# A change to a kernel

A Trainium2 kernel in raw Bass. Each change is traced through the code before it is run; then its result is given, and at the end why.

## The inputs

From the reference program:

~~~python
D_MODEL = 1024
BATCH = 1
SEQ = 512
DEPTH = 2
HEAD_DIM = 64
SB_HEADS = 8
SWA_HEADS = 8
SWA_KV_HEADS = 2
SWA_GROUP = SWA_HEADS // SWA_KV_HEADS
WINDOW = 128
BLOCK = 128
D_FF = 4 * D_MODEL
ROPE_THETA = 10000.0
EPS = 1e-6
NEG = -1e30
SB_W = SB_HEADS * HEAD_DIM
SWA_Q_W = SWA_HEADS * HEAD_DIM
SWA_KV_W = SWA_KV_HEADS * HEAD_DIM
MIX_W = SB_W + SWA_Q_W
IN_W = 3 * SB_W + SWA_Q_W + 2 * SWA_KV_W
kernel_name = "hybrid_stickbreak_swa_sink_block"
_drawn_inputs = setup_inputs
def setup_inputs(seed: int = 0) -> dict:
    key = jax.random.key(seed)
    ks = jax.random.split(key, 12)
    f32 = jnp.float32
    x = jax.random.normal(ks[0], (BATCH, SEQ, D_MODEL), f32)
    positions = jnp.arange(SEQ, dtype=jnp.int32)
    attn_norm = 1.0 + 0.02 * jax.random.normal(ks[1], (DEPTH, D_MODEL), f32)
    w_in = jax.random.normal(ks[2], (DEPTH, D_MODEL, IN_W), f32) * D_MODEL ** -0.5
    sb_norm = 1.0 + 0.02 * jax.random.normal(ks[3], (DEPTH, SB_W), f32)
    swa_norm = 1.0 + 0.02 * jax.random.normal(ks[4], (DEPTH, SWA_Q_W), f32)
    sinks = 0.5 * jax.random.normal(ks[5], (DEPTH, SWA_HEADS), f32)
    w_out = jax.random.normal(ks[6], (DEPTH, MIX_W, D_MODEL), f32) * MIX_W ** -0.5
    mlp_norm = 1.0 + 0.02 * jax.random.normal(ks[7], (DEPTH, D_MODEL), f32)
    w_up = jax.random.normal(ks[8], (DEPTH, D_MODEL, D_FF), f32) * D_MODEL ** -0.5
    w_down = jax.random.normal(ks[9], (DEPTH, D_FF, D_MODEL), f32) * D_FF ** -0.5
    final_norm = 1.0 + 0.02 * jax.random.normal(ks[10], (D_MODEL,), f32)
    return {"x": x, "positions": positions, "attn_norm": attn_norm, "w_in": w_in,
            "sb_norm": sb_norm, "swa_norm": swa_norm, "sinks": sinks, "w_out": w_out,
            "mlp_norm": mlp_norm, "w_up": w_up, "w_down": w_down, "final_norm": final_norm}
def setup_inputs(seed=0):
    import zlib
    import numpy as np
    out = dict(_drawn_inputs(seed))
    spreads = {}
    factors = {'sb_norm': 4.692,
     'swa_norm': 4.351,
     'sinks': 6.128,
     'mlp_norm': 2.934,
     'final_norm': 2.931}
    for name, (base, spread) in spreads.items():
        noise = np.random.default_rng([zlib.crc32(name.encode()), seed]).standard_normal(out[name].shape)
        drawn = base * np.exp(spread * noise) if base else spread * noise
        out[name] = jnp.asarray(drawn.astype(out[name].dtype))
    for name, factor in factors.items():
        out[name] = (out[name] * factor).astype(out[name].dtype)
    return out
~~~

## The kernel

This version passes the check below. Parts that the changes do not touch are left out, as marked.

~~~python
from contextlib import ExitStack
import numpy as np
import concourse.bass as bass
from concourse import mybir
F32 = mybir.dt.float32
F32R = mybir.dt.float32r
I32 = mybir.dt.int32
ALU = mybir.AluOpType
ACT = mybir.ActivationFunctionType
AX = mybir.AxisListType
P = 128
DM = 1024
T = 512
DEPTH = 2
DH = 64
SB_HEADS, SWA_HEADS, KV_HEADS = 8, 8, 2
SB_W, SWA_W = SB_HEADS * DH, SWA_HEADS * DH
PAIRS = SB_HEADS // 2
D_FF = 4 * DM
EPS = 1e-6
NEG = -1e30
THETA = 10000.0
KC = DM // P
NB = T // P
SCALE = DH ** -0.5
IN_TILES = 18
OUT_PACKS = KC // 2
QUARTERS = 4
SWA_OUT, SB_OUT = IN_TILES, IN_TILES + OUT_PACKS
MLP_AT = IN_TILES + 2 * OUT_PACKS
PACKS = MLP_AT + QUARTERS * 2 * KC
SPLIT_SLOTS = 4
RAW_SLOTS = 2
AHEAD = SPLIT_SLOTS - 1
GAINS = KC + KC + KC
SWA_TILE = IN_TILES
SB_TILE = SWA_TILE + KC
MLP_TILE = SB_TILE + KC
CLOSING = (KC - 2, KC - 1)
STORES = [[(0, c) for c in range(0, KC, 2)] + [(1, 0), (1, 4)], [(1, 2), (1, 6)]]
HALF = T // 2
DENSE = MLP_TILE + QUARTERS * 2 * KC
TILES_0 = [
    ("sbk", 0), ("sbq", 0), ("swq", 0), ("swq", 1), ("sbv", 0), ("swk", 0), ("swv", 0), ("sbq", 1),
    ("sbk", 1), ("swq", 2), ("swq", 3), ("sbv", 1), ("sbk", 2), ("sbq", 2), ("sbk", 3), ("sbv", 2),
    ("sbq", 3), ("sbv", 3),
]
TILES_1 = [
    ("sbq", 0), ("swq", 0), ("swk", 0), ("swq", 1), ("sbv", 0), ("sbk", 0), ("swv", 0), ("sbq", 1),
    ("sbk", 1), ("swq", 2), ("swq", 3), ("sbk", 2), ("sbv", 1), ("sbq", 2), ("sbk", 3), ("sbv", 2),
    ("sbv", 3), ("sbq", 3),
]
COLUMN_BLOCK = {"sbq": 0, "sbk": 4, "sbv": 8, "swq": 12, "swk": 16, "swv": 17}
Z_AT = {0: 0, 1: 512, 3: 896, 2: 1024}
Z_LEN = {j: T - P * j for j in range(NB)}
Z_ALL = sum(Z_LEN.values())
LAST_HEAD = SB_HEADS - 1
PIECE_BLOCKS = ((1, 2, 3), (0,))
PIECE_SUMS = [sorted(((j, jj) for j in blocks for jj in range(j, NB)), key=lambda pair: pair[1]) for blocks in PIECE_BLOCKS]
PIECE_LAST = (2, 0)
PIECE_COLUMNS = (slice(Z_AT[1], Z_ALL), slice(0, Z_AT[1]))
PIECES = 2 * SB_HEADS
# ... lines 63 to 105 left out
    def __init__(self, tiles, order):
        self.tiles = tiles
        self.tile_of = {kind: t for t, kind in enumerate(tiles)}
        self.steps = [(word.rstrip("0123456789"), int(word.lstrip("ABCDEFGHKLMNOPQRSTUVWX")))
                      for word in order.split()]
        self.w_use = self.numbered("WS", "WT", "NA", "NW", "NS")
        self.w_norm = {"attention": self.w_use["NA", 0], "swa": self.w_use["NW", 0], "sb": self.w_use["NS", 0],
                       "mlp": len(self.w_use)}
        self.o_use = self.numbered("BA", "WA")
        self.th_use, self.tl_use, self.vl_use = self.numbered("TH"), self.numbered("TL"), self.numbered("VL")
        self.vt_use, self.re_use = self.numbered("VT"), self.numbered("RE")
        self.scaled = self.numbered("TE", "RA")
    def numbered(self, *kinds):
        return {s: n for n, s in enumerate(x for x in self.steps if x[0] in kinds)}
PLANS = [Plan(TILES_0, ORDER_0), Plan(TILES_1, ORDER_1)]
W_USES = len(PLANS[0].w_use) + 1
O_USES = len(PLANS[0].o_use)
QK_TILES, V_TILES = len(PLANS[0].th_use), len(PLANS[0].vl_use)
ROPE_TILES = len(PLANS[0].re_use)
SCALES = len(PLANS[0].scaled)
SWA_STEPS = SWA_HEADS // 4 * NB
SWA_CHUNKS = SWA_HEADS // 2
NORMS = {"attention": 0, "swa": 1, "sb": 2, "mlp": 3}
assert all(p.w_norm["attention"] < p.w_norm["swa"] < p.w_norm["sb"] for p in PLANS)
CREDIT = SPLIT_SLOTS
SPLIT_AT = {0: (MLP_AT - 1, MLP_AT), 2: (MLP_AT + 1,), 4: (MLP_AT + 2,)}
ADDS = KC - 1
START, PASSES = 0, 2 * DEPTH
FULL_AT = [0] + [KC + ADDS * k for k in range(PASSES)]
ADDED_AT = [0, 0]
for k in range(1, PASSES):
    ADDED_AT.append(ADDED_AT[-1] + (ADDS if k % 2 else ADDS - 1))
TWO_PI = 2 * np.pi
ROUND = 1.5 * 2.0 ** 23
PI_BELOW = 3.1415925
def pieces(value, bits, n):
    out = []
    for _ in range(n):
        unit = 2.0 ** (np.floor(np.log2(abs(value))) - bits + 1)
        out.append(float(np.round(value / unit) * unit))
        value -= out[-1]
    return out
TWO_PI_PARTS = pieces(TWO_PI, 12, 3)
def slot_of(p):
    return p % SPLIT_SLOTS
def last_tile(p):
    if p < 0:
        return p
    if p < IN_TILES:
        return p
    if p < MLP_AT:
        return SWA_TILE + 2 * (p - SWA_OUT) + 1
    return MLP_TILE + p - MLP_AT
def free_after(p):
    return last_tile(p - SPLIT_SLOTS)
def build(nc, x_in, positions, weights, gains_in, sinks_in, inv_freq_in, out):
    with ExitStack() as ctx:
        def sb(name, shape, dtype=F32):
            return ctx.enter_context(nc.sbuf_tensor(name, shape, dtype))
        def sem(name):
            return ctx.enter_context(nc.semaphore(name))
        Z3 = ctx.enter_context(nc.psum_tensor("Z", [P, 3, T], F32))
        O = ctx.enter_context(nc.psum_tensor("O", [P, T], F32))
        DW = ctx.enter_context(nc.psum_tensor("DW", [P, 4, T], F32))
        D, W = DW[:, 0:2, :], DW[:, 2:4, :]
        z_main = Z3[:, :, :].rearrange("p a b -> p (a b)")[:, 0:Z_ALL]
        z_last = DW[:, 1:4, :].rearrange("p a b -> p (a b)")[:, 0:Z_ALL]
        Z = [z_last if n == LAST_HEAD else z_main for n in range(SB_HEADS)]
# ... lines 174 to 195 left out
        rms_a = sb("rms_a", [P, T])
# ... lines 197 to 229 left out
        def v_part(kind, j, f):
            heads = vsw[:, :, :, :] if kind == "swv" else vst[:, j % 2]
            return heads.rearrange("p j a d -> p (j a) d")[:, :, f * DH:(f + 1) * DH]
        def qk_part(kind, j, f):
            return {"swq": qsw[:, j % 2, f]}[kind]
        def head(a):
            return slice(a * DH, (a + 1) * DH)
        def gain_of(l, i):
            return gains[:, l * GAINS + i:l * GAINS + i + 1]
        work0, work1 = work[:, 0, 0:T], work[:, 0, T:2 * T]
        count, turns, theta = Z3[:, 0, :], cos[:, :], sin[:, :]
        sq_w = rms_w[:, :].rearrange("p (s i t) -> p s i t", s=2, i=2)
        scratch = {"swa": (flat_probs[:, 0:T], flat_probs[:, T:2 * T])}
        posi = work[:, 1, 2 * P:2 * P + T].bitcast(I32)
        first_half = [slice(0, KC // 2), slice(KC // 2, KC)]
        columns = [slice(h * HALF, (h + 1) * HALF) for h in range(2)]
        closing_bank = [[D[:, (MLP_TILE + KC + d + 1) % 2, 0:HALF] for d in CLOSING],
                        [Z3[:, i, 0:HALF] for i in range(2)]]
        raw_in = [sem(f"raw_in{i}") for i in range(RAW_SLOTS)]
        x_loaded = [sem(f"x_loaded{c}") for c in range(KC)]
        positions_loaded, sinks_loaded, gains_loaded, out_stored = map(sem, (
            "positions_loaded", "sinks_loaded", "gains_loaded", "out_stored"))
        raw_half, w_half_hi, w_half, gained = map(sem, ("raw_half", "w_half_hi", "w_half", "gained"))
        tile_done, half_done, vt_done, w_full, z_full, zx_full, o_full = map(sem, (
            "tile_done", "half_done", "vt_done", "w_full", "z_full", "zx_full", "o_full"))
        (w_hi, kf_hi, v_hi, sb_ln, sb_hi, z_drained, sb_ahi, swa_exp, pt_hi, o_moved, n_ln, n_exp, mw_hi, mb_hi, x_hi,
         sq_full, mlp_relu, mlp_hi, trig, kf_moved, swa_sq) = map(sem, (
             "w_hi", "kf_hi", "v_hi", "sb_ln", "sb_hi", "z_drained", "sb_ahi", "swa_exp", "pt_hi", "o_moved",
             "n_ln", "n_exp", "mw_hi", "mb_hi", "x_hi", "sq_full", "mlp_relu", "mlp_hi", "trig", "kf_moved", "swa_sq"))
        (d_drained, scaled, qk_ready, v_ready, w_drained, sb_sp, sb_split, swa_max, swa_rcp, pt_ready,
         o_drained, swa_o, sb_o, mw_norm, mw_ready, mb_ready, x_full, xa_ready, xm_ready, mlp_sq, u_ready, angle,
         start_summed, y_ready) = map(sem, (
             "d_drained", "scaled", "qk_ready", "v_ready", "w_drained", "sb_sp", "sb_split",
             "swa_max", "swa_rcp", "pt_ready", "o_drained", "swa_o", "sb_o", "mw_norm", "mw_ready", "mb_ready",
             "x_full", "xa_ready", "xm_ready", "mlp_sq", "u_ready", "angle",
             "start_summed", "y_ready"))
        (w_ready, sb_alo, masks, sq_added, start_added, swa_p, swa_summed, turned_sin) = map(sem, (
            "w_ready", "sb_alo", "masks", "sq_added", "start_added", "swa_p", "swa_summed", "turned_sin"))
        x_dram = x_in.rearrange("(c p) t -> p c t", p=P)
        out_dram = out.rearrange("(c p) t -> p c t", p=P)
        block = ctx.enter_context(nc.Block())
        @block.sync
        def _(sp_):
            sp_.dma_start(raw[:, 0, first_half[0]], weights[0][:, 0:KC // 2 * P]).then_inc(raw_half, 16)
            sp_.dma_start(x[:, 1], x_dram[:, 1]).then_inc(x_loaded[1], 16)
            sp_.dma_start(raw[:, 0, first_half[1]], weights[0][:, KC // 2 * P:]).then_inc(raw_in[0], 16)
            for c in range(3, KC):
                sp_.dma_start(x[:, c], x_dram[:, c]).then_inc(x_loaded[c], 16)
            sp_.dma_start(raw[:, 1], weights[1]).then_inc(raw_in[1], 16)
            sp_.dma_start(posi, positions.partition_broadcast(P)).then_inc(positions_loaded, 16)
            sp_.dma_start(inv_freq[:, :], inv_freq_in).then_inc(positions_loaded, 16)
            sp_.dma_start(sinks[:, :], sinks_in.partition_broadcast(P)).then_inc(sinks_loaded, 16)
            def load(at, n):
                sp_.wait_ge(w_ready, at + n + 1)
                sp_.dma_start(raw[:, n % RAW_SLOTS], weights[bass.ds(at + n + RAW_SLOTS, 1)].rearrange(
                    "a p k -> p (a k)")).then_inc(raw_in[n % RAW_SLOTS], 16)
            for n in range(AHEAD):
                sp_.wait_ge(w_ready, n + 1)
                sp_.dma_start(raw[:, n % RAW_SLOTS], weights[n + RAW_SLOTS]).then_inc(raw_in[n % RAW_SLOTS], 16)
            for l, plan in enumerate(PLANS):
                for step, n in plan.steps:
                    if step == "CL":
                        load(l * PACKS, n)
                last = l == DEPTH - 1
                with sp_.Fori(MLP_AT // 2 - 1, PACKS // 2 - 2 if last else (PACKS + AHEAD - 1) // 2) as i:
                    for n in (1, 2):
                        load(l * PACKS + i * RAW_SLOTS, n)
                if last:
                    load(l * PACKS, PACKS - AHEAD)
            for n in range(RAW_SLOTS):
                sp_.wait_ge(raw_in[n], PACKS // 2 * DEPTH * 16)
            for h, c in STORES[0]:
                sp_.wait_ge(y_ready, h * KC + c + 2)
                sp_.dma_start(out_dram[:, c:c + 2, columns[h]], x[:, c:c + 2, columns[h]]).then_inc(out_stored, 16)
            sp_.wait_ge(out_stored, 16 * KC)
        @block.tensor
        def _(pe):
            def products(slot, bank, rhs, chunks, at0, first, last, ready=None):
                for i, c in enumerate(chunks):
                    if ready is not None:
                        ready(c)
                    k, start, stop = at0 + i, first and i == 0, last and i == len(chunks) - 1
                    pe.matmul(bank, w[:, slot, 0, k], rhs[:, 0, c], start=start, stop=False)
                    pe.matmul(bank, w[:, slot, 0, k], rhs[:, 1, c], start=False, stop=False)
                    mm = pe.matmul(bank, w[:, slot, 1, k], rhs[:, 0, c], start=False, stop=stop)
                return mm
            def take(l, p, tile, q=0):
                pe.wait_ge(w_ready, l * PACKS + q * 2 * KC + p + 1)
                pe.wait_ge(d_drained, l * DENSE + q * 2 * KC + tile + 1)
            def add_norm(squares, start, stop):
                return pe.matmul(W[:, 0, :], minus_one[:, :].bitcast(F32), squares, start=start, stop=stop)
            def norm_sum(k):
                pe.wait_ge(sq_added, ADDED_AT[k] + ADDS - 1)
                add_norm(acc[:, 0, :], True, False)
                pe.wait_ge(sq_full, FULL_AT[k] + ADDS)
                add_norm(sq[1], False, True).then_inc(w_full, 1)
            pe.sem_inc(tile_done, CREDIT)
            for l, plan in enumerate(PLANS):
                for step, n in plan.steps:
                    if step == "T":
                        def ready(i):
                            pe.wait_ge(xa_ready, l * KC + i + 1)
                        if l == 0 and n == 0:
                            pe.wait_ge(w_half, 1)
                        else:
                            pe.wait_ge(w_ready, l * PACKS + n + 1)
                        if n < 2 or n > 5:
                            pe.wait_ge(d_drained, l * DENSE + n + 1)
# ... lines 338 to 340 left out
                    elif step == "U":
                        def ready(i):
                            pe.wait_ge(xa_ready, l * KC + i + 1)
                        if l == 0 and n == 0:
                            pe.wait_ge(w_ready, 1)
                        products(slot_of(l * PACKS + n), tile_bank[n], xa, range(KC // 2, KC), KC // 2, False, True,
                                 ready if n == 0 else None).then_inc(tile_done, 1)
                    elif step == "NP":
                        pe.wait_ge(masks, 5)
                        pe.wait_ge(w_drained, 1)
                        pe.wait_ge(start_added, 1)
# ... lines 352 to 361 left out
                    elif step == "NW":
                        pe.wait_ge(swa_summed, l * SWA_STEPS + SWA_STEPS)
                        pe.wait_ge(w_drained, l * W_USES + plan.w_norm["swa"] + 1)
                        add_norm(acc[:, 0, :], True, True).then_inc(w_full, 1)
# ... lines 366 to 390 left out
                    elif step == "WT":
                        b = n % NB
                        pe.wait_ge(swa_p, l * SWA_STEPS + n + 1)
                        pe.wait_ge(w_drained, l * W_USES + plan.w_use[step, n] + 1)
                        for kb in (0, 1) if b else (1,):
# ... lines 396 to 453 left out
                    elif step == "BA":
                        pe.wait_ge(sb_alo, l * PIECES + 2 * n + 2)
                        pe.wait_ge(o_drained, l * O_USES + plan.o_use[step, n] + 1)
                        if n % 2 == 0:
# ... lines 458 to 477 left out
                    def ready(i):
                        pe.wait_ge(mb_ready, l * PAIRS + i + 1)
# ... lines 480 to 487 left out
                        def ready(i):
                            pe.wait_ge(xm_ready, l * KC + i + 1)
# ... lines 490 to 498 left out
                        def ready(i):
                            pe.wait_ge(u_ready, l * QUARTERS * KC + q * KC + i + 1)
# ... lines 501 to 512 left out
            def closing_products(h, i):
                p = MLP_AT + KC + CLOSING[i]
                slot = slot_of((DEPTH - 1) * PACKS + p)
                if h == 0:
                    take(DEPTH - 1, p, MLP_TILE + KC + CLOSING[i], QUARTERS - 1)
                for k in range(KC):
                    for a, b in ((0, 0), (0, 1), (1, 0)):
                        mm = pe.matmul(closing_bank[h][i], w[:, slot, a, k], u[:, b, k, columns[h]],
                                       start=k == a == b == 0, stop=k == KC - 1 and a == 1)
                mm.then_inc(half_done, 1)
            def closing_norm(h):
                sums = W[:, h, columns[h]]
                pe.wait_ge(w_drained, DEPTH * W_USES + 1)
                pe.wait_ge(sq_added, ADDED_AT[PASSES] + ADDS - len(CLOSING))
                pe.matmul(sums, minus_one[:, :].bitcast(F32), acc[:, 0, columns[h]], start=True, stop=False)
                for i, d in enumerate(CLOSING):
                    pe.wait_ge(sq_full, FULL_AT[PASSES] + ADDS - len(CLOSING) + 2 * h + i + 1)
                    mm = pe.matmul(sums, minus_one[:, :].bitcast(F32), sq[d % 2][:, columns[h]], start=False, stop=i == 1)
                mm.then_inc(w_full, 1)
# ... lines 532 to 538 left out
        def _(act):
            def split(l, p, q=0):
                n = q * 2 * KC + p
                at_layer = p % PACKS
                free = free_after(at_layer) + (DENSE if p >= PACKS else q * 2 * KC)
                act.wait_ge(raw_in[p % 2], l * (PACKS // 2 * 16) + q * (KC * 16) + (p // 2 + 1) * 16)
                act.wait_ge(tile_done, l * DENSE + free + 1 + CREDIT)
                act.activation(w[:, slot_of(l * PACKS + p), 0], raw[:, p % 2], ACT.Identity).then_inc(w_hi, 1)
            def norm_exp(use, width, dst, sums=W[:, 0, :]):
                act.wait_ge(w_full, use + 1)
                act.activation(dst, sums, ACT.Ln, scale=-1.0 / width, bias=eps[:, :]).then_inc(n_ln, 1)
                act.drain()
                act.activation(dst, dst, ACT.Exp, scale=-0.5).then_inc(n_exp, 1)
            def chunk_hi(dst, count, c, gain):
                act.wait_ge(x_full, count + 1)
                act.activation(dst[:, 0, c], x[:, c], ACT.Identity, scale=gain).then_inc(x_hi, 1)
            def chunk_square(k, c):
                if c == 0:
                    act.activation(acc[:, 0], x[:, c], ACT.Square)
                else:
                    act.wait_ge(sq_added, ADDED_AT[k] + max(c - 2, 0))
                    act.activation(sq[c % 2], x[:, c], ACT.Square).then_inc(sq_full, 1)
# ... lines 561 to 563 left out
            def first_split(p):
                act.wait_ge(raw_in[p % 2], (p // 2 + 1) * 16)
                act.activation(w[:, slot_of(p), 0], raw[:, p % 2], ACT.Identity).then_inc(w_hi, 1)
            def half_split(h):
                at = first_half[h]
                act.activation(w[:, 0, 0, at], raw[:, 0, at], ACT.Identity).then_inc(w_half_hi if h == 0 else w_hi, 1)
            def first_square(c):
                act.activation(sq_start[c], x[:, c], ACT.Square).then_inc(sq_full, 1)
# ... lines 572 to 586 left out
            for l, plan in enumerate(PLANS):
                for step, n in plan.steps:
                    if step == "CH":
                        split(l, n)
                    elif step == "SN":
                        act.preload_act_table_set("trig_and_small")
                        act.wait_ge(angle, 1)
                        act.activation(sin[:, :], sin[:, :], ACT.Sin)
                        act.activation(cos[:, :], cos[:, :], ACT.Sin).then_inc(trig, 1)
                        act.preload_act_table_set("natural_log_exp_and_others")
                    elif step == "NAE":
# ... lines 598 to 622 left out
                    elif step == "RE":
                        act.wait_ge(scaled, l * SCALES + plan.scaled["TE", n] + 1)
                        for a in range(2):
                            last = act.activation(kf[head(1 - a), n % 2], tile_bank[n][head(a), :], ACT.Identity)
                        last.then_inc(kf_moved, 1)
                    elif step == "VH":
                        kind, j = plan.tiles[n]
                        act.wait_ge(vt_done, l * V_TILES + plan.vt_use["VT", n] + 1)
                        if kind == "sbv" and j >= 2:
                            act.wait_ge(o_full, l * O_USES + plan.o_use["BA", 2 * (j - 2) + 1] + 1)
                        act.activation(v_part(kind, j, 0), tile_bank[n].rearrange("p (m d) -> p m d", d=DH), ACT.Identity).then_inc(v_hi, 1)
                    elif step == "BE":
                        h, at_ = n // 2, PIECE_COLUMNS[n % 2]
                        part = work[:, h % 2, at_]
                        act.wait_ge(z_full, l * PIECES + n + 1)
                        if h > 1:
                            act.wait_ge(sb_alo, l * PIECES + n - 3)
                        act.activation(part, Z[h][:, at_], ACT.Abs)
                        act.drain()
# ... lines 642 to 644 left out
                    elif step == "BH":
                        h, at_ = n // 2, PIECE_COLUMNS[n % 2]
                        act.wait_ge(sb_sp, l * PIECES + n + 1)
                        if h:
                            act.wait_ge(zx_full, l * PIECES + 2 * h)
                        act.activation(sp[:, 0, at_], work[:, h % 2, at_], ACT.Identity).then_inc(sb_hi, 1)
                    elif step == "XE":
                        h, at_ = n // 2, PIECE_COLUMNS[n % 2]
                        act.wait_ge(zx_full, l * PIECES + n + 1)
                        act.activation(work[:, h % 2, at_], Z[h][:, at_], ACT.Exp).then_inc(z_drained, 1)
                    elif step == "XH":
                        h, at_ = n // 2, PIECE_COLUMNS[n % 2]
                        act.drain()
                        if h:
                            act.wait_ge(o_full, l * O_USES + plan.o_use["BA", h - 1] + 1)
                        act.activation(at[:, 0, at_], work[:, h % 2, at_], ACT.Identity).then_inc(sb_ahi, 1)
                    elif step == "BO":
                        act.wait_ge(o_full, l * O_USES + plan.o_use["BA", n] + 1)
                        a, b = n % 2 * DH, (1 - n % 2) * DH
                        act.activation(other[a:a + DH, :], O[b:b + DH, :], ACT.Identity).then_inc(o_moved, 1)
                    elif step == "GH":
                        act.wait_ge(sb_o, l * PAIRS + n + 1)
                        if n == 0:
                            act.wait_ge(tile_done, l * DENSE + IN_TILES + CREDIT)
                        act.activation(mix_sb[:, 0, n], o[:, n % 2], ACT.Identity,
                                       scale=gain_of(l, KC + n)).then_inc(mb_hi, 1)
                    elif step == "WE":
                        act.wait_ge(swa_max, l * SWA_STEPS + n + 1)
# ... lines 673 to 678 left out
                    elif step == "WH":
                        act.wait_ge(w_full, l * W_USES + plan.w_use["WT", n] + 1)
                        kb = 0 if n % NB else 1
                        if n:
                            act.wait_ge(o_full, l * O_USES + plan.o_use["WA", n - 1] + 1)
                        act.activation(pt[:, 0, kb:], W[:, kb:], ACT.Identity).then_inc(pt_hi, 1)
                    elif step == "WO":
                        act.wait_ge(o_full, l * O_USES + plan.o_use["WA", n] + 1)
                        act.activation(other[0:DH, 0:2 * P], O[DH:P, 0:2 * P], ACT.Identity)
                        act.activation(other[DH:P, 0:2 * P], O[0:DH, 2 * P:T], ACT.Identity).then_inc(o_moved, 1)
                    elif step == "SQ":
                        pair, b = divmod(n, NB)
                        act.wait_ge(swa_o, l * SWA_STEPS + n + 1)
                        if n > 1:
                            act.wait_ge(swa_summed, l * SWA_STEPS + n - 1)
                        act.activation(sq_w[:, n % 2], osw[:, 2 * pair:2 * pair + 2, b * P:(b + 1) * P], ACT.Square
                                       ).then_inc(swa_sq, 1)
                    elif step == "MH":
                        act.wait_ge(mw_norm, l * SWA_CHUNKS + n + 1)
                        act.activation(mix_swa[:, 0, n], osw[:, n], ACT.Identity,
                                       scale=gain_of(l, KC + PAIRS + n)).then_inc(mw_hi, 1)
                for d in range(KC):
                    for p in SPLIT_AT.get(d, ()):
# ... lines 702 to 704 left out
                def quarter(q, first, last):
                    for c in range(KC):
                        split(l, MLP_AT + c + AHEAD, q)
                        act.wait_ge(tile_done, l * DENSE + q * 2 * KC + MLP_TILE + c + 1 + CREDIT)
                        act.activation(relu[c % 2], D[:, (MLP_TILE + c + 1) % 2], ACT.Relu).then_inc(mlp_relu, 1)
                        act.wait_ge(mlp_sq, l * QUARTERS * KC + q * KC + c + 1)
                        act.activation(u[:, 0, c], kf[:, c % 2], ACT.Identity).then_inc(mlp_hi, 1)
                        if first and c == 3:
                            norm_exp(l * W_USES + plan.w_norm["mlp"], DM, work1)
                    for d in range(KC):
# ... lines 715 to 718 left out
                        if last:
# ... lines 720 to 723 left out
                                chunk_hi(xa, l * 2 * KC + KC + d, d, gain_of(l, GAINS + d))
                            chunk_square(2 * l + 2, d)
                            if l + 1 == DEPTH:
                                act.drain()
                                act.activation(x[:, d], x[:, d], ACT.Identity, scale=gain_of(DEPTH, d)).then_inc(gained, 1)
                            if l + 1 < DEPTH and d == KC - 1:
                                chunk_hi(xa, l * 2 * KC + KC + d, d, gain_of(l, GAINS + d))
                quarter(0, True, False)
                with act.Fori(1, QUARTERS - 1) as q:
                    quarter(q, False, False)
                quarter(QUARTERS - 1, False, True)
            def closing_square(h, i):
                d = CLOSING[i]
                act.wait_ge(x_full, DEPTH * 2 * KC - len(CLOSING) + 2 * h + i + 1)
                act.wait_ge(sq_added, ADDED_AT[PASSES] + d - 2)
                act.activation(sq[d % 2][:, columns[h]], x[:, d, columns[h]], ACT.Square).then_inc(sq_full, 1)
            def closing_exp(h):
                norm_exp(DEPTH * W_USES + h, DM, work1[:, columns[h]], W[:, h, columns[h]])
            closing_square(0, 0)
            closing_square(0, 1)
            closing_square(1, 0)
            closing_exp(0)
            closing_square(1, 1)
            closing_exp(1)
            for h, c in STORES[1]:
                act.wait_ge(y_ready, h * KC + c + 2)
                act.dma_start(out_dram[:, c:c + 2, columns[h]], x[:, c:c + 2, columns[h]]).then_inc(out_stored, 16)
        @block.gpsimd
        def _(pool):
            def split(l, p, q=0):
                pool.wait_ge(w_hi, l * PACKS + q * 2 * KC + p + 1)
                slot = slot_of(l * PACKS + p)
                pool.tensor_tensor(w[:, slot, 1], raw[:, p % 2], w[:, slot, 0].bitcast(F32), ALU.subtract
                                   ).then_inc(w_ready, 1)
            def add_squares(k, c):
                if c and (k % 2 or c < KC - 1) and (k < PASSES or c not in CLOSING):
                    pool.wait_ge(sq_full, FULL_AT[k] + c)
                    pool.tensor_tensor(acc[:, 0], acc[:, 0], sq[c % 2], ALU.add)
                    pool.drain().then_inc(sq_added, 1)
            def constant(dst, value, fill, compare, base, step, channel):
                pool.memset(dst, value)
                pool.drain()
                pool.affine_select(out=dst, in_=dst, compare_op=compare, fill=fill, base=base,
                                   pattern=[[step, dst.shape[1]]], channel_multiplier=channel)
                pool.drain()
# ... lines 769 to 775 left out
            pool.affine_select(out=window, in_=window, compare_op=ALU.is_gt, fill=NEG, base=0,
                               pattern=[[1, 2 * P]], channel_multiplier=-1)
            pool.drain().then_inc(masks, 1)
            for dst, src in ((ident_r, diag), (minus_tri, tri), (minus_one, row), (band, window)):
                pool.tensor_copy(dst[:, :], src).then_inc(masks, 1)
            pool.wait_ge(sq_full, 2)
            pool.wait_ge(w_ready, 2)
            pool.tensor_tensor(sq_start[0], sq_start[0], sq_start[1], ALU.add).then_inc(start_added, 1)
            split(0, 2)
            pool.memset(group_rows[:, :], 0.0)
# ... lines 786 to 789 left out
            for l, plan in enumerate(PLANS):
                for step, n in plan.steps:
                    if step == "CL":
                        split(l, n)
                    elif step == "XL":
                        h, at_ = n // 2, PIECE_COLUMNS[n % 2]
                        pool.wait_ge(sb_ahi, l * PIECES + n + 1)
                        pool.tensor_tensor(at[:, 1, at_], work[:, h % 2, at_], at[:, 0, at_].bitcast(F32), ALU.subtract
                                           ).then_inc(sb_alo, 1)
                    elif step == "RM":
                        pool.wait_ge(kf_moved, l * ROPE_TILES + plan.re_use["RE", n] + 1)
                        pool.wait_ge(trig, 1)
                        pool.tensor_tensor(kf[:, n % 2], kf[:, n % 2], sin[:, :], ALU.mult).then_inc(turned_sin, 1)
                    elif step == "WN":
                        at0 = 0 if n % NB else P
                        pool.wait_ge(swa_rcp, l * SWA_STEPS + n + 1)
                        pool.tensor_tensor(probs[:, :, at0:], probs[:, :, at0:],
                                           small[:, 4, :].unsqueeze(2).to_broadcast([P, 4, 2 * P - at0]),
                                           ALU.mult).then_inc(swa_p, 1)
                    elif step == "SA":
                        total = acc[:, 0, n % NB * P:(n % NB + 1) * P]
                        pool.wait_ge(swa_sq, l * SWA_STEPS + n + 1)
                        if n < NB:
                            pool.tensor_tensor(total, sq_w[:, n % 2, 0], sq_w[:, n % 2, 1], ALU.add)
                        else:
                            for i in range(2):
                                pool.tensor_tensor(total, total, sq_w[:, n % 2, i], ALU.add)
                                pool.drain()
                        pool.drain().then_inc(swa_summed, 1)
                for d in range(KC):
                    for p in SPLIT_AT.get(d, ()):
                        split(l, p)
                    add_squares(2 * l + 1, d)
                with pool.Fori(0, QUARTERS - 1) as q:
                    for p in range(MLP_AT + AHEAD, MLP_AT + AHEAD + 2 * KC):
                        split(l, p, q)
                for c in range(KC):
                    p = MLP_AT + c + AHEAD
                    split(l, p, QUARTERS - 1)
                for d in range(KC):
                    p = MLP_AT + KC + d + AHEAD
                    if d < KC - AHEAD:
                        split(l, p, QUARTERS - 1)
                    elif l + 1 < DEPTH:
                        split(l, PACKS + d - (KC - AHEAD))
                    add_squares(2 * l + 2, d)
        @block.vector
        def _(dve):
            def norm_mean(count, width, mean, sums=W[:, 0, :]):
                dve.wait_ge(n_ln, count + 1)
                dve.tensor_scalar(mean, sums, -1.0 / width, EPS, ALU.mult, ALU.add).then_inc(w_drained, 1)
            def norm_refine(count, mean, guess, dst):
                dve.drain()
                dve.wait_ge(n_exp, count + 1)
                dve.scalar_tensor_tensor(dst, mean, -0.5, guess, ALU.mult, ALU.mult)
                dve.drain()
                dve.tensor_tensor(dst, dst, guess, ALU.mult)
                dve.drain()
                dve.scalar_tensor_tensor(dst, dst, 1.5, guess, ALU.add, ALU.mult)
                dve.drain()
            def chunk_lo(dst, count, c, gain, ready):
                dve.wait_ge(x_hi, count + 1)
                dve.scalar_tensor_tensor(dst[:, 1, c], x[:, c], gain, dst[:, 0, c].bitcast(F32), ALU.mult,
                                         ALU.subtract).then_inc(ready, 1)
            def half_split(h):
                at = first_half[h]
                return dve.tensor_tensor(w[:, 0, 1, at], raw[:, 0, at], w[:, 0, 0, at].bitcast(F32), ALU.subtract)
            def first_split(p):
                dve.wait_ge(w_hi, p + 1)
                dve.tensor_tensor(w[:, slot_of(p), 1], raw[:, p % 2], w[:, slot_of(p), 0].bitcast(F32), ALU.subtract
                                  ).then_inc(w_ready, 1)
            dve.sem_inc(d_drained, 2)
            dve.sem_inc(w_drained, 1)
# ... lines 863 to 866 left out
            for c in range(KC):
                chunk_lo(xa, c, c, gains[:, c:c + 1], xa_ready)
                if c == 1:
                    dve.wait_ge(w_hi, 1)
                    half_split(1).then_inc(w_ready, 1)
            first_split(1)
            dve.wait_ge(positions_loaded, 32)
# ... lines 874 to 882 left out
            dve.tensor_scalar(neg_sink[:, :], sinks[:, :], -1.0, None, ALU.mult)
            dve.wait_ge(sq_full, 4)
            dve.tensor_tensor(sq_start[2], sq_start[2], sq_start[3], ALU.add).then_inc(start_summed, 1)
            for c in (4, 6):
                dve.wait_ge(sq_full, c + 2)
                dve.tensor_tensor(sq_start[c], sq_start[c], sq_start[c + 1], ALU.add)
            dve.drain()
            dve.tensor_tensor(sq_start[4], sq_start[4], sq_start[6], ALU.add).then_inc(start_summed, 1)
            for l, plan in enumerate(PLANS):
                for step, n in plan.steps:
# ... lines 893 to 924 left out
                    elif step == "TE":
# ... lines 926 to 928 left out
                        dve.scalar_tensor_tensor(dst, tile_bank[n], SCALE if kind in ("sbq", "swq") else 1.0, rms_a[:, :],
                                                 ALU.mult, ALU.mult).then_inc(scaled, 1)
                    elif step == "RS":
                        dve.wait_ge(kf_moved, l * ROPE_TILES + plan.re_use["RE", n] + 1)
                        dve.wait_ge(trig, 1)
                        dve.tensor_tensor(tile_bank[n], tile_bank[n], cos[:, :], ALU.mult)
                        dve.drain()
                    elif step == "RA":
                        dve.wait_ge(turned_sin, l * ROPE_TILES + plan.re_use["RE", n] + 1)
                        dve.tensor_tensor(tile_bank[n], tile_bank[n], kf[:, n % 2], ALU.add).then_inc(scaled, 1)
                    elif step == "TL":
                        kind, j = plan.tiles[n]
# ... lines 941 to 966 left out
                    elif step == "BP":
                        h, at_ = n // 2, PIECE_COLUMNS[n % 2]
                        dve.wait_ge(sb_ln, l * PIECES + n + 1)
                        dve.scalar_tensor_tensor(work[:, h % 2, at_], Z[h][:, at_], 0.0, work[:, h % 2, at_], ALU.max,
                                                 ALU.add).then_inc(sb_sp, 1)
                    elif step == "BL":
                        h, at_ = n // 2, PIECE_COLUMNS[n % 2]
# ... lines 974 to 990 left out
                    elif step == "GL":
                        dve.wait_ge(mb_hi, l * PAIRS + n + 1)
                        dve.scalar_tensor_tensor(mix_sb[:, 1, n], o[:, n % 2], gain_of(l, KC + n),
                                                 mix_sb[:, 0, n].bitcast(F32), ALU.mult, ALU.subtract
# ... lines 995 to 1028 left out
                    elif step == "MN":
                        dve.tensor_tensor(osw[:, n], osw[:, n], rms_w[:, :], ALU.mult).then_inc(mw_norm, 1)
                    elif step == "ML":
                        dve.wait_ge(mw_hi, l * SWA_CHUNKS + n + 1)
                        dve.scalar_tensor_tensor(mix_swa[:, 1, n], osw[:, n], gain_of(l, KC + PAIRS + n),
                                                 mix_swa[:, 0, n].bitcast(F32), ALU.mult, ALU.subtract
                                                 ).then_inc(mw_ready, 1)
                    elif step == "OE":
                        tile = SWA_TILE + n
                        dve.wait_ge(tile_done, l * DENSE + tile + 1 + CREDIT)
                        dve.tensor_tensor(x[:, n], swa_bank[n % len(swa_bank)], x[:, n], ALU.add).then_inc(d_drained, 1)
                for d in range(KC):
                    tile = SB_TILE + d
# ... lines 1042 to 1044 left out
                    dve.drain()
                    dve.tensor_tensor(x[:, d], bank, x[:, d], ALU.add).then_inc(d_drained, 1)
                    dve.drain().then_inc(x_full, 1)
                    if d:
# ... lines 1049 to 1051 left out
                def quarter(q, first, last):
                    for c in range(KC):
                        count = l * QUARTERS * KC + q * KC + c
                        dve.wait_ge(mlp_relu, count + 1)
                        dve.tensor_tensor(kf[:, c % 2], relu[c % 2], relu[c % 2], ALU.mult).then_inc(mlp_sq, 1)
                        dve.sem_inc(d_drained, 1)
                        dve.wait_ge(mlp_hi, count + 1)
                        dve.tensor_tensor(u[:, 1, c], kf[:, c % 2], u[:, 0, c].bitcast(F32), ALU.subtract
                                          ).then_inc(u_ready, 1)
# ... lines 1061 to 1066 left out
                    for d in range(KC):
# ... lines 1068 to 1072 left out
                        dve.drain()
                        dve.tensor_tensor(x[:, d], D[:, (tile + 1) % 2], x[:, d], ALU.add).then_inc(d_drained, 1)
                        if last:
                            dve.drain().then_inc(x_full, 1)
                            if l + 1 < DEPTH:
                                chunk_lo(xa, l * 2 * KC + 2 * KC + d, d, gain_of(l, GAINS + d), xa_ready)
                        else:
                            dve.drain()
                quarter(0, True, False)
                with dve.Fori(1, QUARTERS - 1) as q:
                    quarter(q, False, False)
                quarter(QUARTERS - 1, False, True)
            def closing_add(h, i):
                bank, chunk = closing_bank[h][i], x[:, CLOSING[i], columns[h]]
                dve.wait_ge(half_done, 2 * h + i + 1)
                dve.tensor_tensor(bank, bank, rms2[:, columns[h]], ALU.mult)
                dve.drain()
                dve.tensor_tensor(chunk, bank, chunk, ALU.add)
                dve.drain().then_inc(x_full, 1)
            def closing_mean(h):
                norm_mean(DEPTH * len(NORMS) + h, DM, work0[:, columns[h]], W[:, h, columns[h]])
            def closing_refine(h):
                norm_refine(DEPTH * len(NORMS) + h, work0[:, columns[h]], work1[:, columns[h]], rms_a[:, columns[h]])
            def closing_scale(h, c):
                rms = rms_a[:, columns[h]]
                if c in CLOSING:
                    dve.scalar_tensor_tensor(x[:, c, columns[h]], x[:, c, columns[h]], gain_of(DEPTH, c), rms,
                                             ALU.mult, ALU.mult).then_inc(y_ready, 1)
                else:
                    both = x[:, c:c + 2, columns[h]]
                    dve.tensor_tensor(both, both, rms.unsqueeze(1).to_broadcast([P, 2, HALF]), ALU.mult).then_inc(y_ready, 2)
            closing_add(0, 0)
            closing_add(0, 1)
            closing_add(1, 0)
            closing_mean(0)
            closing_refine(0)
            closing_add(1, 1)
            dve.wait_ge(gained, KC - len(CLOSING))
            closing_scale(0, 0)
            closing_scale(0, 2)
            closing_mean(1)
            closing_scale(0, 4)
            closing_refine(1)
            closing_scale(0, KC - 2)
            closing_scale(0, KC - 1)
            for c in (0, 2, 4, KC - 2, KC - 1):
                closing_scale(1, c)
def kernel(**inputs):
    import concourse.bacc as bacc
    from concourse.bass_utils import run_bass_kernel_spmd
    a = {k: np.ascontiguousarray(v) for k, v in inputs.items()}
    group = SWA_HEADS // KV_HEADS
    pairs = [h for e in range(PAIRS) for h in (e, group + e)]
    swa_rows = np.concatenate([np.arange(h * DH, (h + 1) * DH) for h in pairs])
    in_columns = np.arange(a["w_in"].shape[2])
    turn = np.arange(P).reshape(2, 2, DH // 2).transpose(1, 0, 2).reshape(-1)
    in_columns[3 * SB_W:3 * SB_W + SWA_W] = 3 * SB_W + swa_rows.reshape(PAIRS, P)[:, turn].reshape(-1)
    in_columns[3 * SB_W + SWA_W:3 * SB_W + SWA_W + P] = 3 * SB_W + SWA_W + turn
    def pack(part):
        return part.reshape(KC, P, P).transpose(1, 0, 2)
    order, gains, sinks = [], [], []
    for l in range(DEPTH):
        w_in, w_out, w_up, w_down = a["w_in"][l][:, in_columns], a["w_out"][l], a["w_up"][l], a["w_down"][l]
        for kind, j in PLANS[l].tiles:
            m = COLUMN_BLOCK[kind] + j
            order.append(pack(w_in[:, m * P:(m + 1) * P]))
        for rows in (SB_W + swa_rows, np.arange(SB_W)):
            for k in range(OUT_PACKS):
                order.append(pack(np.concatenate([w_out[rows, d * P:(d + 1) * P] for d in (2 * k, 2 * k + 1)])))
        for q in range(QUARTERS):
            for c in range(KC):
                order.append(pack(w_up[:, (q * KC + c) * P:(q * KC + c + 1) * P]))
            for d in range(KC):
                order.append(pack(w_down[q * DM:(q + 1) * DM, d * P:(d + 1) * P]))
        gains += [a["attn_norm"][l], a["sb_norm"][l], a["swa_norm"][l][swa_rows], a["mlp_norm"][l]]
        sinks += [a["sinks"][l][[g * group + 2 * t + i for t in range(group // 2) for g in range(KV_HEADS)
                                 for i in range(2)]]]
    weights = np.stack(order).reshape(PACKS * DEPTH, P, KC * P)
    gains = np.concatenate(gains + [a["final_norm"]]).reshape(-1, P).T
    half = DH // 2
    inv_freq = np.tile((1.0 / (THETA ** (np.arange(half) * (2.0 / DH)))).astype(np.float32), P // half)[:, None]
    inv_freq[:DH] *= -1
    arrays = {
        "in_x": a["x"][0].T, "in_positions": a["positions"][None, :], "in_weights": weights, "in_gains": gains,
        "in_sinks": np.concatenate(sinks)[None, :], "in_inv_freq": inv_freq,
    }
    arrays = {k: np.ascontiguousarray(v) for k, v in arrays.items()}
    nc = bacc.Bacc("TRN2", target_bir_lowering=False, num_devices=1, dynamic_dma_scratch_size=512)
    args = [nc.dram_tensor(k, v.shape, mybir.dt.from_np(v.dtype), kind="ExternalInput").ap() for k, v in arrays.items()]
    args.append(nc.dram_tensor("out_x", (DM, T), F32, kind="ExternalOutput").ap())
    build(nc, *args)
    r = run_bass_kernel_spmd(nc, [arrays], core_ids=[0])
    return np.ascontiguousarray(r.results[0]["out_x"].T)[None]
~~~

## The check

Each version is built for the chip and then run in the instruction-level simulator with its race detector on. The run must end, and the outputs must be finite and agree with the reference within bounds. A version can fail by a data race, a semaphore race, a deadlock, NaN or inf, wrong values, a read of memory that it has not written, or a refusal by the build. The simulator fills memory that was never written with NaN and refuses most reads of bytes that still belong to an earlier tile. The race detector takes semaphore waits and drains, with what follows from them, as order. Queue order serves between TensorE's matmuls and transposes, except in the row-tile case below; on another engine it does not order a compute instruction's write after an earlier compute instruction's read, whatever the distance. It also counts as data races, when nothing orders them, two engines on one PSUM bank and 32-partition quadrant, reads included; two matmuls from different row tiles of one tiling mode into one bank and quadrant; and two Pool instructions in which different Q7 cores both read or both write the same 16 partitions, the cores being counted from each operand's start partition. A wait on an engine's compute instruction covers its earlier compute instructions. Most reads of SBUF or PSUM bytes last written under another tensor's name are refused, padding included.

## Change 1, to the kernel above

~~~diff
--- before.py
+++ after.py
@@ -37,7 +37,8 @@
 SB_TILE = SWA_TILE + KC
 MLP_TILE = SB_TILE + KC
 CLOSING = (KC - 2, KC - 1)
-STORES = [[(0, c) for c in range(0, KC, 2)] + [(1, 0), (1, 4)], [(1, 2), (1, 6)]]
+VECTOR_SCALES, GPSIMD_SCALES = [[0, 2], [2, 4, 6]], [[4, 6], [0]]
+STORES = [[(0, c) for c in range(0, KC, 2)] + [(1, 2), (1, 4)], [(1, 0), (1, 6)]]
 HALF = T // 2
 DENSE = MLP_TILE + QUARTERS * 2 * KC
 TILES_0 = [
@@ -253,21 +254,32 @@
         tile_done, half_done, vt_done, w_full, z_full, zx_full, o_full = map(sem, (
             "tile_done", "half_done", "vt_done", "w_full", "z_full", "zx_full", "o_full"))
         (w_hi, kf_hi, v_hi, sb_ln, sb_hi, z_drained, sb_ahi, swa_exp, pt_hi, o_moved, n_ln, n_exp, mw_hi, mb_hi, x_hi,
-         sq_full, mlp_relu, mlp_hi, trig, kf_moved, swa_sq) = map(sem, (
+         sq_full, mlp_relu, mlp_hi, trig, kf_moved, swa_sq, rms_moved) = map(sem, (
              "w_hi", "kf_hi", "v_hi", "sb_ln", "sb_hi", "z_drained", "sb_ahi", "swa_exp", "pt_hi", "o_moved",
-             "n_ln", "n_exp", "mw_hi", "mb_hi", "x_hi", "sq_full", "mlp_relu", "mlp_hi", "trig", "kf_moved", "swa_sq"))
+             "n_ln", "n_exp", "mw_hi", "mb_hi", "x_hi", "sq_full", "mlp_relu", "mlp_hi", "trig", "kf_moved", "swa_sq", "rms_moved"))
         (d_drained, scaled, qk_ready, v_ready, w_drained, sb_sp, sb_split, swa_max, swa_rcp, pt_ready,
          o_drained, swa_o, sb_o, mw_norm, mw_ready, mb_ready, x_full, xa_ready, xm_ready, mlp_sq, u_ready, angle,
-         start_summed, y_ready) = map(sem, (
+         start_summed, y_vector, closing_rms) = map(sem, (
              "d_drained", "scaled", "qk_ready", "v_ready", "w_drained", "sb_sp", "sb_split",
              "swa_max", "swa_rcp", "pt_ready", "o_drained", "swa_o", "sb_o", "mw_norm", "mw_ready", "mb_ready",
              "x_full", "xa_ready", "xm_ready", "mlp_sq", "u_ready", "angle",
-             "start_summed", "y_ready"))
-        (w_ready, sb_alo, masks, sq_added, start_added, swa_p, swa_summed, turned_sin) = map(sem, (
-            "w_ready", "sb_alo", "masks", "sq_added", "start_added", "swa_p", "swa_summed", "turned_sin"))
+             "start_summed", "y_vector", "closing_rms"))
+        (w_ready, sb_alo, masks, sq_added, start_added, swa_p, swa_summed, turned_sin, y_gpsimd) = map(sem, (
+            "w_ready", "sb_alo", "masks", "sq_added", "start_added", "swa_p", "swa_summed", "turned_sin", "y_gpsimd"))
         x_dram = x_in.rearrange("(c p) t -> p c t", p=P)
         out_dram = out.rearrange("(c p) t -> p c t", p=P)
         block = ctx.enter_context(nc.Block())
+        rms_o = [O[:, columns[h]] for h in range(2)]
+        def both_by_rms(h, c, rms):
+            both = x[:, c:c + 2, columns[h]]
+            return both, both, rms.unsqueeze(1).to_broadcast([P, 2, HALF]), ALU.mult
+        def gains_applied(h, c):
+            return KC + 2 * h if c in CLOSING else KC - len(CLOSING)
+        def wait_scaled(engine, h, c):
+            if c in VECTOR_SCALES[h]:
+                engine.wait_ge(y_vector, h * len(VECTOR_SCALES[0]) + VECTOR_SCALES[h].index(c) + 1)
+            else:
+                engine.wait_ge(y_gpsimd, h * len(GPSIMD_SCALES[0]) + GPSIMD_SCALES[h].index(c) + 1)
         @block.sync
         def _(sp_):
             sp_.dma_start(raw[:, 0, first_half[0]], weights[0][:, 0:KC // 2 * P]).then_inc(raw_half, 16)
@@ -299,7 +311,7 @@
             for n in range(RAW_SLOTS):
                 sp_.wait_ge(raw_in[n], PACKS // 2 * DEPTH * 16)
             for h, c in STORES[0]:
-                sp_.wait_ge(y_ready, h * KC + c + 2)
+                wait_scaled(sp_, h, c)
                 sp_.dma_start(out_dram[:, c:c + 2, columns[h]], x[:, c:c + 2, columns[h]]).then_inc(out_stored, 16)
             sp_.wait_ge(out_stored, 16 * KC)
         @block.tensor
@@ -739,14 +751,27 @@
                 act.activation(sq[d % 2][:, columns[h]], x[:, d, columns[h]], ACT.Square).then_inc(sq_full, 1)
             def closing_exp(h):
                 norm_exp(DEPTH * W_USES + h, DM, work1[:, columns[h]], W[:, h, columns[h]])
+            def closing_gain(h, i):
+                d = CLOSING[i]
+                act.activation(x[:, d, columns[h]], x[:, d, columns[h]], ACT.Identity, scale=gain_of(DEPTH, d)).then_inc(gained, 1)
+            def rms_copy(h):
+                act.wait_ge(closing_rms, h + 1)
+                act.activation(rms_a[:, columns[h]], rms_o[h], ACT.Identity).then_inc(rms_moved, 1)
             closing_square(0, 0)
             closing_square(0, 1)
             closing_square(1, 0)
             closing_exp(0)
+            closing_gain(0, 0)
+            closing_gain(0, 1)
+            closing_gain(1, 0)
+            rms_copy(0)
             closing_square(1, 1)
+            act.drain()
+            closing_gain(1, 1)
             closing_exp(1)
+            rms_copy(1)
             for h, c in STORES[1]:
-                act.wait_ge(y_ready, h * KC + c + 2)
+                wait_scaled(act, h, c)
                 act.dma_start(out_dram[:, c:c + 2, columns[h]], x[:, c:c + 2, columns[h]]).then_inc(out_stored, 16)
         @block.gpsimd
         def _(pool):
@@ -833,6 +858,11 @@
                     elif l + 1 < DEPTH:
                         split(l, PACKS + d - (KC - AHEAD))
                     add_squares(2 * l + 2, d)
+            for h in range(2):
+                pool.wait_ge(rms_moved, h + 1)
+                for c in GPSIMD_SCALES[h]:
+                    pool.wait_ge(gained, gains_applied(h, c))
+                    pool.tensor_tensor(*both_by_rms(h, c, rms_a[:, columns[h]])).then_inc(y_gpsimd, 1)
         @block.vector
         def _(dve):
             def norm_mean(count, width, mean, sums=W[:, 0, :]):
@@ -1090,32 +1120,24 @@
                 dve.tensor_tensor(chunk, bank, chunk, ALU.add)
                 dve.drain().then_inc(x_full, 1)
             def closing_mean(h):
-                norm_mean(DEPTH * len(NORMS) + h, DM, work0[:, columns[h]], W[:, h, columns[h]])
+                norm_mean(DEPTH * len(NORMS) + h, DM, rms_o[h], W[:, h, columns[h]])
             def closing_refine(h):
-                norm_refine(DEPTH * len(NORMS) + h, work0[:, columns[h]], work1[:, columns[h]], rms_a[:, columns[h]])
+                norm_refine(DEPTH * len(NORMS) + h, rms_o[h], work1[:, columns[h]], rms_o[h])
+                dve.sem_inc(closing_rms, 1)
             def closing_scale(h, c):
-                rms = rms_a[:, columns[h]]
-                if c in CLOSING:
-                    dve.scalar_tensor_tensor(x[:, c, columns[h]], x[:, c, columns[h]], gain_of(DEPTH, c), rms,
-                                             ALU.mult, ALU.mult).then_inc(y_ready, 1)
-                else:
-                    both = x[:, c:c + 2, columns[h]]
-                    dve.tensor_tensor(both, both, rms.unsqueeze(1).to_broadcast([P, 2, HALF]), ALU.mult).then_inc(y_ready, 2)
+                dve.wait_ge(gained, gains_applied(h, c))
+                dve.tensor_tensor(*both_by_rms(h, c, rms_o[h])).then_inc(y_vector, 1)
             closing_add(0, 0)
             closing_add(0, 1)
             closing_add(1, 0)
             closing_mean(0)
             closing_refine(0)
             closing_add(1, 1)
-            dve.wait_ge(gained, KC - len(CLOSING))
             closing_scale(0, 0)
             closing_scale(0, 2)
             closing_mean(1)
-            closing_scale(0, 4)
             closing_refine(1)
-            closing_scale(0, KC - 2)
-            closing_scale(0, KC - 1)
-            for c in (0, 2, 4, KC - 2, KC - 1):
+            for c in VECTOR_SCALES[1]:
                 closing_scale(1, c)
 def kernel(**inputs):
     import concourse.bacc as bacc
~~~

### Trace

1. The diff, hunk by hunk.
- Constants: `VECTOR_SCALES = [[0,2],[2,4,6]]`, `GPSIMD_SCALES = [[4,6],[0]]`; `STORES` swaps (1,0) and (1,2) between SP and ScalarE.
- Semaphores: `y_ready` goes; `rms_moved`, `y_vector`, `closing_rms`, `y_gpsimd` arrive.
- Helpers: `rms_o[h] = O[:, columns[h]]` (PSUM), `both_by_rms`, `gains_applied`, `wait_scaled`.
- SP: store waits become `wait_scaled`.
- ScalarE: `closing_gain` scales chunks 6 and 7 of `x` in place and increments `gained`; `rms_copy` reads `rms_o[h]`, writes `rms_a`, increments `rms_moved`; one drain is added.
- GpSimd: three multiplies of `x` pairs by `rms_a`, incrementing `y_gpsimd`.
- VectorE: mean and refined rms move from `work0`/`rms_a` into `O`; `closing_rms` is incremented; scaling reads `rms_o[h]` and waits on `gained` per pair.

2. Are the operands legal, so that the build accepts? `O` is `[P, T]` fp32: 512 × 4 = 2048 bytes, exactly one bank, with `rms_o[0]` at columns 0–255 and `rms_o[1]` at 256–511. The Trainium skill, "PSUM — Partial Sum Buffer", allows a VectorE instruction one tensor input from PSUM and requires 4-byte writes.
- `norm_mean`: input `W[:, h, ...]` (PSUM), fp32 output in `O`. One PSUM input.
- `norm_refine`: `mean` or `dst` is in `O`; `guess` is `work1`, carved from `work` in SBUF. One PSUM input in each of the three instructions.
- `closing_scale`: `x` (SBUF) and the broadcast of `rms_o[h]`. One PSUM input.
- GpSimd reads `x` and `rms_a`, both `sb` tensors, so it never touches PSUM.
No allocation is added, and the semaphore count grows by three. The operands are legal.

3. Does `mean == dst` spoil the refinement? The first instruction computes `dst = (mean * -0.5) * guess` element for element at identical addresses, and `mean` is not read again. Drains separate the three instructions. `rms_o[h]` is written by `closing_mean(h)` under the name `O` before any read. The values stay as before.

4. Do the counts meet? `gained` gets one increment per unclosed chunk in the last quarter, likely 6; the passing wait `KC - len(CLOSING)` = 6 shows at least that many. The guard around it is in `quarter`, partly left out. The new increments are (0,0)→7, (0,1)→8, (1,0)→9, (1,1)→10.
- `gains_applied(0,6)` = 8 covers chunks 6 and 7 of half 0; `gains_applied(1,6)` = 10 covers half 1; other pairs need 6.
- `y_vector`: (0,0)→1, (0,2)→2, (1,2)→3, (1,4)→4, (1,6)→5. `wait_scaled` gives 1, 2, 2+0+1=3, 4, 5.
- `y_gpsimd`: (0,4)→1, (0,6)→2, (1,0)→3. `wait_scaled` gives 1, 2, 2+0+1=3.
- Stores: SP has 4+2 and ScalarE 2, so 8 × 16 = 128 = `16 * KC`, and each (h, c) pair is scaled once and stored once.
Every wait value matches its producer, and each new semaphore has a single incrementing engine.

5. Is there a cycle? With B = 30 and `x_full` at B before the closing section, `closing_add` brings it to 31, 32, 33, then 34.
- `rms_copy(0)` waits `closing_rms >= 1`, from `closing_refine(0)`, which needs `n_exp` from `closing_exp(0)`, earlier on ScalarE.
- `closing_square(1,1)` waits `x_full >= 34`, from `closing_add(1,1)`, which needs only `half_done >= 4` from TensorE's products.
- `closing_mean(1)` waits `n_ln` from `closing_exp(1)`, which needs `w_full` from `closing_norm(1)`, fed by `closing_square(1,1)`.
- `closing_scale(1,6)` waits `gained >= 10`, issued before `closing_exp(1)`.
Each wait points to something that does not depend on the waiter. The order of TensorE's closing calls is not printed. The printed waits form no cycle.

6. Does `closing_gain` overwrite `x` while `closing_square` still reads it? Squares (0,0), (0,1), (1,0) precede `closing_exp(0)`, which holds `act.drain()` between Ln and Exp, and the three gains follow it. `closing_gain(1,1)` follows the added `act.drain()`. Both cases are closed by a drain. The stores read `x` after `y_vector` or `y_gpsimd`, which follow the `gained` waits.

7. GpSimd's accesses. It reads `rms_a` after `rms_moved >= h + 1`, attached to the copy itself. Its three outputs are disjoint from each other and from VectorE's pairs, and all operands start at partition 0, so each core keeps its own 16 partitions. The plain `dve.sem_inc(closing_rms, 1)` follows the last `dve.drain()` of `norm_refine`, so the copy reads a finished value. Nothing is open here.

8. Do two engines meet on bank `O`? The same PSUM page warns that any two engines on one bank and quadrant collide, reads against reads and disjoint columns included; the check counts this as a data race. Both engines cover all 128 partitions here.
- ScalarE: `act.wait_ge(closing_rms, 1)`, then `act.activation(rms_a[...], rms_o[0], ACT.Identity).then_inc(rms_moved, 1)` reads `O`.
- VectorE, after raising `closing_rms` to 1: `closing_add(1,1)` touches `Z3[:, 1]` and `x`, not `O`. Next, `closing_scale(0,0)` waits `gained >= 6` and reads `rms_o[0]`.
- Does anything place the copy before that read? `gained` reached 6 in the last quarter, long before `rms_copy(0)`; even 9 is reached ahead of the copy. `half_done >= 4` comes from `closing_products`, whose printed waits are `w_ready` and `d_drained`. VectorE never waits on `rms_moved`.
- Does anything place the read before the copy? The copy's only wait is `closing_rms >= 1`, raised before `closing_scale(0,0)` issues.
The copy and `closing_scale(0,0)` are unordered on bank `O`; `closing_scale(0,2)` stands the same way.

9. The remaining `O` pairs. `closing_mean(1)` writes `rms_o[1]` after `n_ln` from `closing_exp(1)`, a later ScalarE instruction than `rms_copy(0)`; that wait covers the copy, so this pair is ordered. `rms_copy(1)` waits `closing_rms >= 2`, after which VectorE runs `closing_scale(1,2)` and `(1,4)` with `gained >= 6` and `(1,6)` with `gained >= 10`, all met before the copy issues. This is a second unordered pair on the same bank. In the version before the change the rms lived in SBUF and only VectorE read it.

10. Weighing. The build has no ground to refuse, the counts agree, no cycle shows, and the arithmetic is unchanged. The missing order between ScalarE's `rms_copy(0)` and VectorE's `closing_scale(0,0)` on bank `O` holds on every schedule, since no wait or drain links the two, and it is met before the matching pair for half 1. The forecast is a data race, reported as a PSUM bank conflict of two readers on `O`.

Verdict before the run: it fails with a data race (chance of passing: 5 in 100).

### Result

The version failed with a data race.

~~~text
PsumBankConflict: PSUM bank conflict (core 0): DVE READ(O) and the earlier Activation READ(O) both use PSUM bank 3, partitions 0-31, and nothing orders them: the earlier instruction is Activation instruction #873 and engine DVE is only synchronized with Activation instructions through #869.
Prior Instruction I-7313 : ACT Activation wait:S[closing_rms]>=1 out=[dt.float32@rms_a_set:[[512, 128], [1, 256]]] in=[dt.float32@O_set:[[512, 128], [1, 256]], 0, 1, 0] func=ActivationFunctionType.Identity  update:S[rms_moved]++1
Current Instruction I-9724 : DVE TensorTensor wait:S[gained]>=6 out=[dt.float32@x_set:[[4096, 128], [512, 2], [1, 256]]] in=[dt.float32@x_set:[[4096, 128], [512, 2], [1, 256]], dt.float32@O_set:[[512, 128], [0, 2], [1, 256]]] op=AluOpType.mult  update:S[y_vector]++1
~~~

## Trying a fix

Steps 8 and 9 found this: DVE's `closing_scale` read, waiting only `gained>=6`, is ordered through Activation #869, while #873 is `rms_copy(0)` on bank 3. `closing_scale` must wait for `rms_moved >= h + 1`; one line there covers both halves.

~~~diff
--- before.py
+++ after.py
@@ -1126,4 +1126,5 @@
                 dve.sem_inc(closing_rms, 1)
             def closing_scale(h, c):
+                dve.wait_ge(rms_moved, h + 1)
                 dve.wait_ge(gained, gains_applied(h, c))
                 dve.tensor_tensor(*both_by_rms(h, c, rms_o[h])).then_inc(y_vector, 1)
~~~

Every VectorE scaling read of `O` now follows the ScalarE copy of its half, and `rms_copy(1)` follows the half 0 reads through `closing_rms >= 2`. The risk is a cycle: each copy needs only `closing_refine(h)`, and `closing_square(1, 1)` needs `closing_add(1, 1)`, all ahead of the scale that waits. The counts 1 and 2 match the copies. A hidden fault in the GpSimd multiplies or the stores remains possible but unlikely. Chance of passing: 90 in 100.

The patched version passed the check.

The run confirms the cure: each VectorE read of `O` in `closing_scale` now waits for ScalarE's copy of its half, and nothing in the closing section deadlocks. It gives up the overlap of a copy with VectorE's scaling of the same half, which the bank rule forbids. The patched version was not run on a chip.

## Why change 1 failed

The rule comes from the Trainium skill, "PSUM — Partial Sum Buffer": two engines on one bank and quadrant collide, read against read included. By that page, overlapping accesses on a chip raise `PSUM_COLLISION` and colliding readers mostly get wrong data, so a run on a chip could give wrong data too (not run). In the first kernel the closing rms sat in SBUF, in `rms_a`, where this bank rule does not apply.

The trace in hindsight. Step 8 decided it, naming both instructions of the pair before the run. The patched version's pass settles what the trace left to the run: the build accepts the operands of step 2, the counts of step 4 are reached, and TensorE's unprinted closing order makes no deadlock with step 5's waits. Step 4's six earlier `gained` increments rested on a left-out guard in `quarter`, and the trace flagged that. Step 9's second pair, `rms_copy(1)` against the half 1 scales, was not reached by the failing run; in the patched version the same wait with `h + 1` orders it.

To carry over. When a change moves a value into PSUM and a second engine reads or writes that bank, list every access of each engine to it. For each pair on two engines that share a 32-partition quadrant, find what orders them, directly or through a chain of waits, two reads included. A semaphore that releases the second engine does not hold back the producer's own later reads.
